# A change to a kernel

A Trainium2 kernel in Tile. Each change is traced through the code before it is run; then its result is given, and at the end why.

## The inputs

From the reference program:

~~~python
D_MODEL = 1024
BATCH = 1
SEQ = 512
DEPTH = 1
PLE_DIM = 256
N_HEADS = 8
HEAD_DIM = 64
N_KV_HEADS = 2
HEADS_PER_GROUP = N_HEADS // N_KV_HEADS
L_CMP = 32
D_STRIDE = 16
CMP_HIDDEN = 256
L_SLC = 64
N_SEL = 16
WINDOW = 512
Q_BLOCK = 128
N_BUCKETS = 32
MAX_EXACT = N_BUCKETS // 2
MAX_DISTANCE = 128
D_CONV = D_MODEL // 2
CONV_WIDTH = 31
D_FF = 2816
FFN_CONV_WIDTH = 3
EPS = 1e-6
NEG = -1e30
FORCE = 1e4
N_CONV_IN = 2 * D_CONV
N_Q = N_HEADS * HEAD_DIM
N_KV = 6 * N_KV_HEADS * HEAD_DIM
N_NSA_GATE = 3 * N_HEADS
N_MERGE = 2 * D_MODEL
N_IN = N_CONV_IN + N_Q + N_KV + N_NSA_GATE + N_MERGE
kernel_name = "hybrid_conformer_nsa_gated_block"
_first_inputs = setup_inputs
_narrow_inputs = setup_inputs
~~~

The reference program's inputs, by name, type and shape:

~~~text
x: float32 [1, 512, 1024]
p: float32 [1, 1, 512, 256]
rel_bias: float32 [32, 8]
norm_mix: float32 [1, 1024]
w_in: float32 [1, 1024, 4376]
conv_dw_w: float32 [1, 31, 512]
conv_dw_b: float32 [1, 512]
conv_ln_g: float32 [1, 512]
conv_ln_b: float32 [1, 512]
w_conv_out: float32 [1, 512, 1024]
cmp_pe_k: float32 [1, 32, 64]
cmp_pe_v: float32 [1, 32, 64]
w_ck1: float32 [1, 2048, 256]
w_ck2: float32 [1, 256, 64]
w_cv1: float32 [1, 2048, 256]
w_cv2: float32 [1, 256, 64]
w_attn_out: float32 [1, 512, 1024]
w_out: float32 [1, 1024, 1024]
norm_ffn: float32 [1, 1024]
w_up: float32 [1, 1024, 5632]
ffn_dw_w: float32 [1, 3, 5632]
ffn_dw_b: float32 [1, 5632]
w_down: float32 [1, 2816, 1024]
norm_ple: float32 [1, 1024]
w_ple_gate: float32 [1, 1024, 1024]
w_ple: float32 [1, 256, 1024]
norm_final: float32 [1024]
~~~

## The kernel

This version passes the check below. Parts that the changes do not touch are left out, as marked.

~~~python
import math
from contextlib import ExitStack
import numpy as np
import concourse.bass as bass
import concourse.tile as tile
from concourse import mybir
from concourse._compat import with_exitstack
F32 = mybir.dt.float32
F32R = mybir.dt.float32r
AF = mybir.ActivationFunctionType
ALU = mybir.AluOpType
AX = mybir.AxisListType
P = 128
S = 512
D = 1024
NT = S // P
KC = D // P
NH = 8
DH = 64
NG = 2
HPG = 4
NCMP = 31
L_CMP = 32
D_CONV = 512
CONV_W = 31
D_FF = 2816
NF = D_FF // P
PLE = 256
EPS = 1e-6
BIG = 1e30
ACT_SCALED = ((2,), (0,), (0, 1), (0, 1, 2))
N_BEFORE = 21
LATE = 2
PARTS = 2
X_AT = 6
CMP_AT = 9
Z_NAMES = "01cv2kKA3BCD"
SCORE_AT = {1: ((0, 1, 2, 3),), 2: ((0, 1), (2, 3)), 3: ((0, 1), (2,), (3,)), 4: ((0, 1), (2,), (3,), ())}
SCALE_AT = {1: ((0, 1, 2, 3),), 2: ((0, 1, 2, 3), ()), 3: ((0, 1), (2, 3), ()), 4: ((0, 2), (1, 3), (), ())}
CAT_WAIT = 1
TAPS_Z = (0.63, 0.63, 0.63, 0.63, 0.63, 0.63, 0.63, 0.63, 0.63, 0.63, 0.63, 0.71, 0.63, 0.63, 0.63, 0.63, 0.72, 0.72, 0.64, 0.7, 0.7, 0.7, 0.7, 0.7)
TAIL = (0, 0.41, 0.03, 0.41, 0.72, 0.86, 0.86, 0.72, 0.34, 0.36, 1.24, 0.86, 1.0, 0.86, 0.86, 0.86, 0.86, 0.86)
FILL = (2.0, 2.08, 2.08, 2.08, 2.08, 1.76, 1.8, 2.08, 1.29, 2.42, 2.42, 2.42, 2.42, 2.05, 2.09, 2.29, 1.86, 2.09)
N_STEPS = (1, 2, 3, 4)
ORDER = [(t, g, b) for t in (3, 2, 1, 0) for g in range(NG) for b in range(2)]
TAPS = (0.53, 0.94, 0.94, 0.94, 0.94, 0.9, 0.9, 0.9, 0.9, 2.1, 1.57, 2.63, 2.1, 0.7, 0.7, 0.7, 0.7, 0.74)
WARM = 3
WJ = 528
VL = 656
C_U = 0
C_Q = 1024
C_KV = 1536
C_NG = 2304
C_MG = 2328
def _t5_bucket(n):
    n = np.maximum(n, 0)
    nf = np.maximum(n, 16).astype(np.float32)
    large = 16 + (np.log(nf / np.float32(16)) / np.float32(math.log(8.0)) * np.float32(16)).astype(np.int32)
    return np.where(n < 16, n, np.minimum(large, 31))
def _constants():
    i = np.arange(VL)
    dist = 511 - i
    neg_onehot = np.zeros((33, VL), np.float32)
    bucket = np.where(dist >= 0, _t5_bucket(dist), 32)
    neg_onehot[bucket, i] = -1.0
    ident = np.eye(P, dtype=np.float32)
    cmask = (np.arange(P)[:, None] >= 16 * np.arange(8)[None, :] + 31).astype(np.float32)
    return neg_onehot, np.ascontiguousarray(np.concatenate([ident, cmask], axis=1))
@with_exitstack
def block_kernel(ctx: ExitStack, tc: tile.TileContext, x, p, rel_bias, norm_mix, w_in, conv_dw_w, conv_dw_b,
                 conv_ln_g, conv_ln_b, w_conv_out, cmp_pe_k, cmp_pe_v, w_ck1, w_ck2, w_cv1, w_cv2,
                 w_attn_out, w_out, norm_ffn, w_up, ffn_dw_w, ffn_dw_b, w_down, norm_ple, w_ple_gate,
                 w_ple, norm_final, neg_onehot, consts_in, out):
    nc = tc.nc
    pool = lambda name, bufs, **kw: ctx.enter_context(tc.tile_pool(name=name, bufs=bufs, **kw))
    cst = pool("cst", 1)
    sb = pool("sb", 1)
    psum = pool("psum", 1, space=bass.MemoryType.PSUM)
    dram = pool("dram", 1, space=bass.MemoryType.DRAM)
    PHASE_TAGS = (("A", "B", "VV", "W", "accX", "aT", "oT"),
                  ("x2", "hf", "ppT", "ple", "tt", "second", "gain"))
    phases = [tc.tile_pool(name=name, bufs=1, reuse_waits="tile") for name in ("mixers", "channels")]
    phase = [phases[0].__enter__(), None]
    def next_phase():
        phases[0].__exit__(None, None, None)
        phase[:] = None, ctx.enter_context(phases[1])
    ctx.enter_context(tc.manual_schedule())
    def ps(shape=(P, 512)):
        return psum.tile(list(shape), F32, name="ps", tag="ps", bufs=8)
    def work(name, shape, dtype=F32, tag=None, bufs=1):
        tag = tag or name
        home = next((p_ for p_, tags in zip(phase, PHASE_TAGS) if tag in tags), sb)
        return home.tile(list(shape), dtype, name=name, tag=tag, bufs=bufs)
    def f32(ap):
        return ap.bitcast(F32)
    def hi_of(dst, src, scale=1.0):
        nc.scalar.activation(dst, src, AF.Copy, scale=scale)
    def lo_of(dst, src, hi, engine=nc.vector):
        engine.tensor_tensor(dst, src, f32(hi), op=ALU.subtract)
    def cols(w, k0, nk, c0, n):
        return w[k0 * P:(k0 + nk) * P, c0:c0 + n].rearrange("(k p) n -> p k n", p=P)
    def mm_w(o, hl, j, cs, a_hi, a_lo, start, stop):
        nc.tensor.matmul(o, hl[:, 0, j, cs], a_hi, start=start, stop=False)
        nc.tensor.matmul(o, hl[:, 0, j, cs], a_lo, start=False, stop=False)
        nc.tensor.matmul(o, hl[:, 1, j, cs], a_hi, start=False, stop=stop)
    def mm_block(o, hl, j0, a, start):
        for k in range(4):
            nc.tensor.matmul(o, hl[:, 0, j0 + k, :], a[:, 0, k, :], start=start and k == 0, stop=False, skip_group_check=True)
            nc.tensor.matmul(o, hl[:, 0, j0 + k, :], a[:, 1, k, :], start=False, stop=False, skip_group_check=True)
            nc.tensor.matmul(o, hl[:, 1, j0 + k, :], a[:, 0, k, :], start=False, stop=k == 3, skip_group_check=True)
    def mm_a(o, a_hi, a_lo, w_hi, w_lo, start, stop):
        nc.tensor.matmul(o, a_hi, w_hi, start=start, stop=False)
        nc.tensor.matmul(o, a_hi, w_lo, start=False, stop=False)
        nc.tensor.matmul(o, a_lo, w_hi, start=False, stop=stop)
    pieces = []
    def z_piece(c0):
        pieces.append((("z", c0), [cols(w_in, 0, KC, c0, P)], KC, P, "whl"))
    def cmp_piece(kv, q):
        pieces.append((("cmp", kv, q), [cols((w_ck1, w_cv1)[kv], 4 * q, 4, 0, 256)], 4, 256, None))
    ple = {}
    def rows_pieces(name, w, ks):
        for n in range(2):
            for i in range(0, len(ks), 2):
                nk = len(ks[i:i + 2])
                pieces.append(((name, n, ks[i]), [cols(w, ks[i], nk, 512 * n, 512)], nk, 512, "whl"))
    def ple_piece(n):
        pieces.append((("ple", n), [cols(w_ple, 0, 2, 512 * n, 512)], 2, 512, "whl"))
    def glu_pieces(c):
        return [C_U + D_CONV + c * P, C_U + c * P]
    by_name = {"c": [C_KV], "v": [C_KV + P], "k": [C_KV + 2 * P], "K": [C_KV + 4 * P]}
    by_name.update({str(c): glu_pieces(c) for c in range(4)})
    by_name.update({"ABCD"[c]: [C_Q + c * P] for c in range(4)})
    Z_ORDER = [c0 for name in Z_NAMES for c0 in by_name[name]] + [C_MG + m * P for m in range(16)]
    CMP_AFTER = CMP_AT
    for i, c0 in enumerate(Z_ORDER):
        z_piece(c0)
        if CMP_AFTER <= i < CMP_AFTER + 8:
            cmp_piece((i - CMP_AFTER) // 4, (i - CMP_AFTER) % 4)
    MIX_ORDER = tuple((name, m2) for name in ("co", "ao") for m2 in range(4))
    for name, m2 in MIX_ORDER:
        w = w_conv_out if name == "co" else w_attn_out
        pieces.append(((name, m2), [cols(w, 0, 4, 256 * m2, 256)], 4, 256, "whl"))
    rows_pieces("out", w_out, list(range(KC)))
    def up_raw(f):
        pieces.append((("11raw", f), [cols(w_up, 0, KC, f * P, P)], KC, P, "first"))
        pieces.append((("22raw", f), [cols(w_up, 0, KC, (NF + f) * P, P)], KC, P, "second"))
    def up_sums(*names):
        for name, f in names:
            pieces.append(((name, f), None, 4 if name == "22" else KC, P, "add" if name in ("a", "b") else "sum"))
    FFN_GROUPS = ((0, 7), (7, 14), (14, NF))
    DOWN_IN = {f1 + 1: (f0, f1) for f0, f1 in FFN_GROUPS if f1 < NF}
    up_raw(0)
    up_sums(("a", 0), ("b", 0))
    up_raw(1)
    ple_piece(0)
    up_sums(("a", 1), ("11", 0), ("11", 1), ("t12", 0), ("t34", 0), ("b", 1), ("t12", 1), ("22", 0))
    for f in range(1, NF):
        if f + 1 < NF:
            up_raw(f + 1)
            up_sums(("a", f + 1), ("b", f + 1))
        if f + 2 < NF:
            up_sums(("11", f + 1))
        if f in DOWN_IN:
            f0, f1 = DOWN_IN[f]
            rows_pieces("down%d" % f0, w_down, list(range(f0, f1)))
        up_sums(("t34", f))
        if f + 2 < NF:
            up_sums(("t12", f + 1))
        if f + 2 == NF:
            up_sums(("11", f + 1))
        up_sums(("22", f))
        if f + 2 == NF:
            up_sums(("t12", f + 1))
    rows_pieces("down%d" % FFN_GROUPS[-1][0], w_down, list(range(*FFN_GROUPS[-1])))
    ple_piece(1)
    rows_pieces("gate", w_ple_gate, list(range(KC)))
    CUT = 4
    class Stream:
        limit, parts = CUT, 1
        adds = 1
        dmas = cuts = taken = raws = wholes = seconds = hls = call = 0
        def __init__(self):
            self.raw, self.hl, self.asked, self.stages = {}, {}, {}, []
            self.block, self.sums = {}, {}
            self.last, self.mark = None, work("mark", (P, 1))
        def pump(self, force=False, most=9):
            most += self.cuts
            while self.stages:
                self.work()
            while self.cuts < min(self.dmas, most) and (force or self.asked[self.cuts] < self.call):
                i = self.cuts
                key, _, a, b, tag = pieces[i]
                if tag in ("first", "second"):
                    self.blocks(key[1], self.raw[i], tag)
                    most += 1
                elif tag == "add":
                    if self.stages or not self.adds:
                        break
                    self.adds -= 1
                    self.add(*key)
                elif tag == "sum":
                    src, at = self.sums[key]
                    if self.hls >= self.limit or self.call < at:
                        break
                    hl = work("whl", (P, 2, a, b), F32R, tag="whl", bufs=CUT)
                    self.hl[i] = hl
                    self.cut(hl, src, a)
                    if key[0] == "22" and key[1] > 0:
                        self.last = f32(hl[:, 1, a - 1, b - 1:])
                    self.hls += 1
                    self.seconds -= key[0] == "22"
                    self.raws -= key[0] == "11"
                elif tag is not None:
                    if tag == "whl" and self.hls >= self.limit:
                        break
                    hl = work("whl", (P, 2, a, b), F32R, tag=tag, bufs=CUT if tag == "whl" else 1)
                    self.hl[i] = hl
                    self.cut(hl, self.raw[i], a)
                    if key == ("ple", 0):
                        self.last = f32(hl[:, 1, a - 1, b - 1:])
                    self.hls += tag == "whl"
                    self.raws -= key != ("ple", 0)
                self.cuts += 1
            while self.dmas < len(pieces):
                i = self.dmas
                key, srcs, a, b, tag = pieces[i]
                if tag in ("sum", "add"):
                    self.asked[i] = self.call
                    self.dmas += 1
                    continue
                if key == ("ple", 0):
                    ple[0] = work("ple", (P, NT, 512))
                    raw = ple[0][:, 2:4, :]
                else:
                    n, home, most = self.raws, "wraw", 2
                    if tag is None:
                        n, home = self.wholes, "pT"
                    elif tag == "second":
                        n, home = self.seconds, "second"
                        if key[1] > 1:
                            home, most = "second" if key[1] % 2 else "pT", 3 if 3 in hsum else n
                    if n == most:
                        break
                    raw = work("wraw", (P, a, b), tag=home, bufs=2)
                    self.raws += tag not in (None, "second")
                c = 0
                for src in srcs:
                    n = src.shape[-1]
                    nc.sync.dma_start(raw[:, :, c:c + n], src)
                    c += n
                self.raw[i], self.asked[i] = raw, self.call
                self.seconds += tag == "second"
                self.wholes += tag is None
                self.dmas += 1
            self.call += 1
        def blocks(self, f, raw, tag):
            for name, j in zip(("11", "21") if tag == "first" else ("12", "22"), (0, 4)):
                self.block[name, f] = raw[:, j:j + 4]
            if tag == "first":
                self.sums["11", f] = raw, self.call
            else:
                self.sums["22", f] = raw[:, 4:8], self.call
        def add(self, name, f):
            to = work("tt", (P, KC, P), tag="tt", bufs=3)
            at = lambda name: self.block[name, f]
            sub = lambda to, x_, y_: nc.gpsimd.tensor_tensor(to, x_, y_, op=ALU.subtract)
            if name == "a":
                t1, t2 = to[:, 0:4], to[:, 4:8]
                if self.last is not None:
                    nc.gpsimd.tensor_copy(self.mark, self.last)
                    self.last = None
                self.block["t2", f] = t2
                sub(t1, at("12"), at("11"))
                sub(t2, at("22"), t1)
                self.sums["t12", f] = to, self.call + 1
            else:
                sub(to[:, 4:8], at("21"), at("t2"))
                sub(to[:, 0:4], at("22"), at("12"))
                self.sums["t34", f] = to, self.call + 1
        def cut(self, hl, raw, a, engine=nc.vector):
            n = self.parts
            ks = [slice(a * j // n, a * (j + 1) // n) for j in range(n)]
            for j in range(n + 1):
                def stage(j=j):
                    if j < n:
                        hi_of(hl[:, 0, ks[j]], raw[:, ks[j]])
                    if j:
                        lo_of(hl[:, 1, ks[j - 1]], raw[:, ks[j - 1]], hl[:, 0, ks[j - 1]], engine)
                self.stages.append(stage)
            self.work()
        def work(self):
            if self.stages:
                self.stages.pop(0)()
        def take(self, *key):
            while pieces[self.taken][4] in ("first", "second", "add"):
                self.taken += 1
            i = self.taken
            assert pieces[i][0] == key, (pieces[i][0], key)
            if i >= self.cuts - 2:
                while self.stages:
                    self.work()
            self.taken += 1
            for _ in range(9):
                if self.cuts <= i:
                    self.pump(force=True)
                    while self.stages:
                        self.work()
            return self.hl[i] if pieces[i][4] is not None else self.raw[i]
        def done(self):
            self.hls -= 1
        def done_raw(self):
            self.wholes -= 1
    st = Stream()
    x_rows = x.rearrange("(t p) d -> t p d", p=P)
    xt = []
    def load_x(t):
        xt.append(work("xin", (P, D), tag="act", bufs=8))
        nc.sync.dma_start(xt[t], x_rows[t])
    def load_gain(g):
        gb = work("gain", (P, D), tag="gain") if phase[1] else work("gain", (P, D), tag="oT", bufs=2)
        nc.sync.dma_start(gb, bass.AP(tensor=g.tensor, offset=g.offset, ap=[[0, P], [1, D]]))
        return gb[:, 0:512], gb[:, 512:D]
    VNG = ((0, 3), (3, 3), (6, 2))
    vraw = work("vraw", (P, KC, 280), tag="B", bufs=2)
    def load_vng(k0, nk):
        nc.sync.dma_start(vraw[:, k0:k0 + nk, 0:P], cols(w_in, k0, nk, C_KV + 3 * P, P))
        nc.sync.dma_start(vraw[:, k0:k0 + nk, P:280], cols(w_in, k0, nk, C_KV + 5 * P, P + 24))
    grow = work("grow", (1, D), tag="act", bufs=8)
    nc.sync.dma_start(grow, norm_mix.unsqueeze(0))
    load_x(0)
    ci = cst.tile([P, P + 8], F32, name="ci")
    nc.sync.dma_start(ci, consts_in)
    ident = ci[:, :P]
    cmask = ci[:, P:P + 8]
    load_vng(*VNG[0])
    load_x(1)
    load_vng(*VNG[1])
    load_x(2)
    load_vng(*VNG[2])
    load_x(3)
    st.pump()
    sg = cst.tile([P, NT, 3 * NH], F32, name="sg")
    mhalf = cst.tile([P, 1], F32, name="mhalf")
    nc.gpsimd.memset(mhalf, -0.5)
    ones = work("ones", (1, P), tag="sc", bufs=2)
    nc.gpsimd.memset(ones, 1.0)
    gain = [ps(), ps()]
    for n in range(2):
        nc.tensor.matmul(gain[n], ones, grow[:, n * 512:(n + 1) * 512], start=True, stop=True)
    warm = ps()
    for _ in range(WARM):
        nc.tensor.matmul(warm[:, :P], ones, grow[:, 0:P], start=True, stop=True)
    nc.scalar.activation(sg[:, 0, 0:1], mhalf, AF.Sigmoid)
    class Norm:
        def __init__(self, row, gain):
            self.row, self.gain = row, gain
            self.ss = work("ss", (P, 3), tag="ss", bufs=8)
        def half(self, n):
            return self.row[:, n * 512:(n + 1) * 512]
        def square_sum(self, i, n):
            junk = work("junk", (P, 512), tag="tmp", bufs=3)
            nc.scalar.activation(junk, self.half(n), AF.Square, scale=D ** -0.5, accum_out=self.ss[:, i:i + 1])
        def first(self):
            self.square_sum(0, 0)
            nc.gpsimd.tensor_scalar(self.ss[:, 1:2], self.ss[:, 0:1], EPS, None, op0=ALU.add)
        def second(self):
            self.square_sum(2, 1)
            self.finish()
        def finish(self):
            ss = self.ss
            self.rs = work("rstd", (P, 1), tag="rstd", bufs=4)
            nc.gpsimd.tensor_tensor(self.rs, ss[:, 2:3], ss[:, 1:2], op=ALU.add)
            nc.gpsimd.tensor_tensor(self.rs, self.rs, mhalf, op=ALU.pow)
        def rows(self, halves=False):
            if halves:
                self.h = [work("hhalf", (P, 512), tag="S", bufs=8) for _ in range(2)]
            else:
                h = work("hrow", (P, 2, 512), tag="pT", bufs=2)
                self.h = [h[:, n] for n in range(2)]
            for n in range(2):
                nc.vector.scalar_tensor_tensor(self.h[n], self.half(n), self.rs, self.gain[n],
                                               op0=ALU.mult, op1=ALU.mult)
        def to_T(self, hT, t):
            for n in range(2):
                pt = ps((P, 4, P))
                for k in range(4):
                    nc.tensor.transpose(pt[:, k, :], self.h[n][:, k * P:(k + 1) * P], ident)
                ks, ts = slice(4 * n, 4 * n + 4), slice(t * P, (t + 1) * P)
                hi_of(hT[:, 0, ks, ts], pt)
                lo_of(hT[:, 1, ks, ts], pt, hT[:, 0, ks, ts])
    def vec_rows(name, parts):
        R = sum(a.shape[0] for a in parts)
# ... lines 393 to 397 left out
        v = cst.tile([P, R], F32, name=name)
        def turn():
            pt = ps((P, P))
            nc.tensor.transpose(pt[:, :R], nat[:R, :], ident[:R, :R])
            nc.vector.tensor_copy(v, pt[:, :R])
# ... lines 403 to 405 left out
    VV = work("VV", (P, NT, 2 * NG, 2, DH), F32R, tag="VV")
    vng_w, vng_o = [], {}
    def vng_cut(i, engine):
        k0, nk = VNG[i]
        hl = work("vhl", (P, 2, nk, 280), F32R, tag="whl", bufs=CUT)
        hi_of(hl[:, 0], vraw[:, k0:k0 + nk])
        engine.tensor_tensor(hl[:, 1], vraw[:, k0:k0 + nk], f32(hl[:, 0]), op=ALU.subtract)
        vng_w.append(hl)
        st.hls += 1
    def vng(t, *parts):
# ... lines 416 to 425 left out
        if 2 in parts:
# ... lines 427 to 429 left out
            lo_of(VV[:, t, :, 1, :], v, VV[:, t, :, 0, :])
    norms = [Norm(xt[t], gain) for t in range(NT)]
    def norm_in(t):
        norms[t].first()
        norms[t].second()
        norms[t].rows()
    rel = cst.tile([33, NH], F32, name="rel")
# ... lines 437 to 443 left out
    n0.first()
    h0 = work("hrow", (P, 2, 512), tag="pT", bufs=2)
    n0.h = [h0[:, n] for n in range(2)]
    nc.vector.tensor_tensor_reduce(n0.h[1], n0.half(1), n0.half(1), 1.0 / D, 0.0, op0=ALU.mult, op1=ALU.add,
# ... lines 448 to 454 left out
    norms[1].first()
    norms[1].second()
    norms[0].to_T(hT, 0)
    norms[1].rows()
    vng_cut(1, nc.vector)
    norms[2].first()
    norms[2].second()
    vng(0, 0)
    norms[1].to_T(hT, 1)
# ... lines 464 to 466 left out
    norms[3].first()
    norms[3].second()
    vng(0, 2)
    norms[2].to_T(hT, 2)
    norms[3].rows()
    vng(1, 0, 1, 2)
    norms[3].to_T(hT, 3)
    st.pump()
    vng(2, 0, 1, 2)
    turn_convw()
    turn_convv()
    vng(3, 0, 1, 2)
    half_gb = cst.tile([P, 8], F32, name="half_gb")
    nc.gpsimd.tensor_scalar(half_gb, convv[:, 4:12], 0.5, None, op0=ALU.mult)
    for _ in VNG:
        st.done()
    st.pump()
    W = work("W", (P, NH, WJ), tag="W")
    vdram = dram.tile([16, NH, VL], F32, name="vdram")
    def bias_table():
        vrow = work("vrow", (NH, VL), tag="act", bufs=8)
        for c0, c1 in ((0, 512), (512, VL)):
            pv = ps()
            nc.tensor.matmul(pv[:NH, :c1 - c0], rel, oh[:, c0:c1], start=True, stop=True)
            nc.scalar.activation(vrow[:, c0:c1], pv[:NH, :c1 - c0], AF.Copy)
        return vrow
    def bias_store(vrow):
        nc.sync.dma_start(vdram.rearrange("c h i -> h c i"), vrow.unsqueeze(1).to_broadcast([NH, 16, VL]))
    def bias_load():
        for a in range(0, P, 16):
            nc.sync.dma_start(W[a:a + 16], bass.AP(tensor=vdram.tensor, offset=vdram.offset + 127 - a,
                                                   ap=[[NH * VL - 1, 16], [VL, NH], [1, WJ]]))
            yield
    def z_chunk(c0, evac):
        st.pump()
        hl = st.take("z", c0)
        o = ps()
        for k in range(KC):
            mm_w(o, hl, k, slice(0, P), hT[:, 0, k, :], hT[:, 1, k, :], k == 0, k == KC - 1)
            if k % 2 == 1:
                st.work()
            yield
        st.done()
        evac(o)
    KQ = work("KQ", (P, 2, 2, NG, S), F32R, tag="B", bufs=2)
    QQ = work("QQ", (P, NH, S), F32R, tag="B", bufs=2)
    def k_evac(b, o):
        halves = (slice(0, DH), slice(DH, P))
        for g in range(NG):
            hi_of(KQ[halves[0], b, 0, g, :], o[halves[g], :])
        for g in range(NG):
            lo_of(KQ[halves[0], b, 1, g, :], o[halves[g], :], KQ[halves[0], b, 0, g, :])
        for part in range(2):
            for g in range(NG):
                hi_of(KQ[halves[1], b, part, g, :], f32(KQ[halves[0], b, part, g, :]))
    def q_evac(c, o):
        halves = (slice(0, DH), slice(DH, P))
        for r in range(2):
            hi_of(QQ[halves[0], 2 * c + r, :], o[halves[r], :], -0.125)
        for r in range(2):
            nc.vector.scalar_tensor_tensor(QQ[halves[1], 2 * c + r, :], o[halves[r], :], -0.125,
                                           f32(QQ[halves[0], 2 * c + r, :]), op0=ALU.mult, op1=ALU.subtract)
    KCt = cst.tile([P, 2, NG, 32], F32R, name="KCt")
    VC = cst.tile([32, NG, 2, DH], F32R, name="VC")
    nc.gpsimd.memset(f32(KCt), 0.0)
    nc.gpsimd.memset(f32(VC), 0.0)
    peT = cst.tile([P, 2, L_CMP], F32, name="peT")
    w2k = cst.tile([P, 2, 2, DH], F32, name="w2k")
    w2v = cst.tile([P, 2, DH], F32, name="w2v")
    def load_pe():
        pe_nat = work("pe_nat", (L_CMP, 2, NG, DH), tag="sc", bufs=2)
        for g in range(NG):
            nc.sync.dma_start(pe_nat[:, 0, g, :], cmp_pe_k)
            nc.sync.dma_start(pe_nat[:, 1, g, :], cmp_pe_v)
        return pe_nat
    def turn_pe(pe_nat):
        pe_ps = ps((P, 2, L_CMP))
        for kv in range(2):
            nc.tensor.transpose(pe_ps[:, kv, :], pe_nat[:, kv].rearrange("l g d -> l (g d)"), ident[:L_CMP, :L_CMP])
        nc.vector.tensor_copy(peT, pe_ps)
    def load_w2():
        for a in range(2):
            nc.sync.dma_start(w2k[:, :, a, :], w_ck2.rearrange("(k p) d -> p k d", p=P))
        nc.sync.dma_start(w2v, w_cv2.rearrange("(k p) d -> p k d", p=P))
    kpe, Xw = {}, {}
    def kpe_evac(kv, o):
        for ab in range(2):
            kp = work("kpe", (P, 512), tag="S", bufs=8)
            pe = peT[:, kv, 16 * ab:16 * ab + 16]
            nc.vector.tensor_tensor(kp.rearrange("p (c l) -> p c l", l=16), o.rearrange("p (c l) -> p c l", l=16),
                                    pe.unsqueeze(1).to_broadcast([P, 32, 16]), op=ALU.add)
            kpe[kv, ab] = kp
    def cmp_x(kv):
        Xw[kv] = []
        for ab in range(2):
            xa = work("X", (P, NG, S), tag="act", bufs=8)
            for g in range(NG):
                for r in range(2):
                    nc.sync.dma_start(xa[r * DH:(r + 1) * DH, g, 0:S - r], kpe[kv, ab][g * DH:(g + 1) * DH, r:S])
            Xw[kv].append(xa)
    hid_ps = {}
    def cmp_chunk(kv, q):
        if q == 0:
            hid_ps[kv] = [ps((P, NG, NCMP)) for _ in range(2)]
        st.pump()
        raw = st.take("cmp", kv, q)
        for jj in range(4):
# ... lines 574 to 581 left out
    def cmp_hidden(kv):
        hid[kv] = work("hid", (P, 2, 2 * NCMP), tag="sc", bufs=2)
        for hf in range(2):
            nc.scalar.activation(hid[kv][:, hf, :], hid_ps[kv][hf].rearrange("p g c -> p (g c)"), AF.Gelu_apprx_tanh)
    def cmp_k():
        o = ps((P, NG, NCMP))
        for hf in range(2):
            nc.tensor.matmul(o.rearrange("p g c -> p (g c)"), w2k[:, hf].rearrange("p a d -> p (a d)"),
                             hid[0][:, hf, :], start=hf == 0, stop=hf == 1)
        hi_of(KCt[:, 0, :, 0:NCMP], o)
        lo_of(KCt[:, 1, :, 0:NCMP], o, KCt[:, 0, :, 0:NCMP])
    def cmp_v():
        o = ps((NCMP, NG, DH))
        for g in range(NG):
            for hf in range(2):
                nc.tensor.matmul(o[:, g, :], hid[1][:, hf, g * NCMP:(g + 1) * NCMP], w2v[:, hf, :],
                                 start=hf == 0, stop=hf == 1)
        hi_of(VC[0:NCMP, :, 0, :], o)
        lo_of(VC[0:NCMP, :, 1, :], o, VC[0:NCMP, :, 0, :])
# ... lines 601 to 603 left out
    def gate_evac(c, o):
        s2[c] = work("s2", (P, 512), tag="tmp", bufs=3)
        nc.scalar.activation(s2[c], o, AF.Sigmoid)
    def conv_evac(c, o):
        while c >= 3 and len(conv_left(c - 3)):
            next(conv_pace.gen)
        a = work("aT", (P, CONV_W - 1 + S), tag="aT", bufs=3)
        nc.gpsimd.memset(a[:, :CONV_W - 1], 0.0)
        nc.vector.tensor_tensor(a[:, CONV_W - 1:], o, s2[c], op=ALU.mult)
        k = CONV_W - 1
        nc.scalar.activation(acc[:, c, :], a[:, k:k + S], AF.Identity, scale=convw[:, 4 * k + c:4 * k + c + 1],
                             bias=convv[:, c:c + 1])
        chains.append([(c, a, k) for k in range(CONV_W - 1)])
# ... lines 617 to 629 left out
    def conv_tail():
        pts, nrms, mvs, brs, ths = {}, {}, {}, {}, {}
        for s in range(NT + 2):
            t = s
            if t < NT:
                pts[t] = ps()
                for c in range(4):
# ... lines 637 to 642 left out
            t = s - 1
            if 0 <= t < NT:
                nrms[t] = work("nrm", (P, 512), tag="tmp", bufs=3)
                nb = work("bnb", (P, 1), tag="bnb", bufs=2)
# ... lines 647 to 651 left out
            t = s
            if t < NT:
                bst = work("bst", (P, 6), tag="bst", bufs=2)
                nc.vector.bn_stats(bst, pts[t])
# ... lines 656 to 673 left out
    def conv_left(c):
        return [1 for chain in chains for x_ in chain if x_[0] == c]
    mg = {}
    def mg_evac(m, o):
        if m % 2 == 0:
            mg[m // 2] = work("mg", (P, 2, 512), tag="act", bufs=8)
        nc.scalar.activation(mg[m // 2][:, m % 2, :], o, AF.Tanh, scale=0.5)
# ... lines 681 to 683 left out
    def part_hi(pt, n):
        n_pT[0] += 1
        if n_pT[0] % 3 == 0 and LATE == 2:
            a = work("pT", (P, 2, 512), F32R, tag="whl", bufs=CUT)
        else:
            a = work("pT", (P, 2, 512), F32R, tag="pT", bufs=2)
        hi_of(a[:n, 0, :], pt[:n])
        return a, lambda: lo_of(a[:n, 1, :], pt[:n], a[:n, 0, :])
    def pv_mm(po, v, a, n, start, stop):
        nc.tensor.matmul(po, v, a[:n, 0, :], start=start, stop=False)
        nc.tensor.matmul(po, v, a[:n, 1, :], start=False, stop=stop)
    def cmp_scores(t):
        n = 8 * t + 8
# ... lines 697 to 709 left out
    def cmp_probs(t):
        n = 8 * t + 8
        sc = sc_of[t]
        r = work("cr", (P, NH), tag="cr", bufs=2)
        nc.vector.tensor_reduce(r, sc[:, :, :n], axis=AX.X, op=ALU.add)
        nc.vector.reciprocal(r, r)
        nc.vector.tensor_tensor(r, r, sg[:, t, 0:3 * NH:3], op=ALU.mult)
        if t == 0:
            nc.vector.tensor_tensor(sc[:, :, :n], sc[:, :, :n], cmask.unsqueeze(1).to_broadcast([P, NH, n]), op=ALU.mult)
        nc.vector.tensor_tensor(sc[:, :, :n], sc[:, :, :n], r.unsqueeze(2).to_broadcast([P, NH, n]), op=ALU.mult)
    class Unit:
        def __init__(self, t, g, b):
            self.t, self.g, self.b, self.nk = t, g, b, (t + 1) * P
            self.m = work("am", (P, HPG), tag="am", bufs=4)
            self.sum = work("asum", (P, HPG), tag="asum", bufs=4)
            per = min(HPG, 512 // self.nk)
            self.n_s = HPG // per
            self.use_act = s_live[0] + self.n_s > 8
            if self.use_act:
                tiles = [work("S", (P, 2, 512), tag="act", bufs=8) for _ in range((self.n_s + 1) // 2)]
                halves = [x_[:, i, :] for x_ in tiles for i in range(2)]
            else:
                halves = [work("S", (P, 512), tag="S", bufs=8) for _ in range(self.n_s)]
                s_live[0] += self.n_s
            self.S = [halves[j // per][:, (j % per) * self.nk:(j % per + 1) * self.nk] for j in range(HPG)]
# ... lines 735 to 747 left out
        def expo(self, j):
            nc.scalar.activation(self.S[j], self.S[j], AF.Exp, scale=-1.0, bias=self.m[:, j:j + 1],
                                 accum_out=self.sum[:, j:j + 1])
        def ratio(self):
            self.r = work("ar", (P, HPG), tag="ar", bufs=4)
            s0 = self.g * HPG * 3 + 1 + self.b
            nc.vector.reciprocal(self.r, self.sum)
            nc.vector.tensor_tensor(self.r, self.r, sg[:, self.t, s0:s0 + 3 * HPG - 2:3], op=ALU.mult)
        def scale(self, j):
            if j in ACT_SCALED[self.t]:
                nc.scalar.activation(self.S[j], self.S[j], AF.Copy, scale=self.r[:, j:j + 1])
            else:
                nc.vector.tensor_scalar(self.S[j], self.S[j], self.r[:, j:j + 1], None, op0=ALU.mult)
        def turned(self, k):
            pt = ps()
            for j in range(HPG):
                nc.tensor.transpose(pt[:, j * P:(j + 1) * P], self.S[j][:, k * P:(k + 1) * P], ident)
            if k == self.t and not self.use_act:
                s_live[0] -= self.n_s
            return part_hi(pt, P)
        def pv(self, k, a):
            key = self.t, self.g
            first = key not in po_of
            if first:
                po_of[key] = ps()
            pv_mm(po_of[key], VV[:, k, self.b * NG + self.g].rearrange("p a d -> p (a d)"), a, P, first, False)
    s_live = [0]
    def cmp_turned(t, g):
        n = 8 * t + 8
        pt = ps()
        for j in range(HPG):
            nc.tensor.transpose(pt[:n, j * P:(j + 1) * P], sc_of[t][:, g * HPG + j, :n], ident)
        return part_hi(pt, n)
    def cmp_pv(t, g, a):
        n = 8 * t + 8
        pv_mm(po_of[t, g], VC[:n, g].rearrange("p a d -> p (a d)"), a, n, False, True)
    def o_evac(t, g):
        po = po_of[t, g]
        ts = slice(t * P, (t + 1) * P)
        tmp = work("otmp", (DH, 512), tag="tmp", bufs=3)
        nc.scalar.activation(tmp, po[DH:P, :], AF.Copy)
        for r in range(2):
            a = po[0:DH, :].rearrange("p (j q) -> p j q", q=P)[:, r::2, :]
            b_ = tmp.rearrange("p (j q) -> p j q", q=P)[:, r::2, :]
            nc.vector.tensor_tensor(oT[g][r * DH:(r + 1) * DH, :, ts], a, b_, op=ALU.add)
    def attention(order):
        units = [None] * len(order)
        cmp_seen, late = {}, []
        def step(place, fn=None):
            late.append(fn)
            yield place
            if len(late) > LATE:
                f = late.pop(0)
                if f:
                    f()
        def ahead(i):
            if i < len(order):
                units[i] = Unit(*order[i])
                t = order[i][0]
                if t not in cmp_seen:
                    cmp_seen[t] = i
                    cmp_scores(t)
        def close(i):
            if i < len(order):
                units[i].ratio()
                if cmp_seen[order[i][0]] == i:
                    cmp_probs(order[i][0])
# ... lines 815 to 824 left out
        exps = []
        for i, key in enumerate(order):
            t, g, b = key
            u = units[i]
            n = max(t + 1, N_STEPS[t])
# ... lines 830 to 832 left out
            for k in range(n):
                lo = fn = None
                if k <= t:
                    a, lo = u.turned(k)
                    fn = lambda u=u, k=k, a=a: u.pv(k, a)
                for unit, j in exps:
# ... lines 839 to 856 left out
                def fn(t=t, g=g, a=a):
                    cmp_pv(t, g, a)
                    o_evac(t, g)
# ... lines 860 to 862 left out
    class Pace:
        def __init__(self, gen, rate):
            self.gen, self.rate, self.credit, self.live = gen, rate, 0.0, True
        def __call__(self, n=1.0):
            self.credit += self.rate * n
            while self.live and self.credit >= 1:
                self.credit -= 1
                try:
                    next(self.gen)
                except StopIteration:
                    self.live = False
        def drain(self):
            while self.live:
                self.credit = 1
                self.rate = 0
                self()
    conv_pace = Pace(conv_steps(), 1.0)
    def run(gen):
        for _ in gen:
            conv_pace()
# ... lines 883 to 895 left out
    st.parts = PARTS
# ... lines 897 to 931 left out
    def part_conv():
        for c in range(4):
            hi_of(cat[:, 0, 0, c, :], acc[:, c, :])
            lo_of(cat[:, 0, 1, c, :], acc[:, c, :], cat[:, 0, 0, c, :])
    def mixer_out(name, kind, m2, done):
        st.pump()
        hl = st.take(name, m2)
        for mm in range(2):
# ... lines 940 to 948 left out
    def conv_done_(m, o):
        g_ = mg[m // 2][:, m % 2, :]
        nc.vector.scalar_tensor_tensor(g_, g_, 1.0, o, op0=ALU.add, op1=ALU.mult)
# ... lines 952 to 968 left out
    st.limit = CUT - 1 if LATE == 2 else CUT
# ... lines 970 to 977 left out
    st.limit, st.parts = CUT, 1
# ... lines 979 to 983 left out
    def attn_done(m, o):
        ysum[m] = work("t1", (P, 512), tag="S", bufs=8)
        nc.vector.scalar_tensor_tensor(ysum[m], mg[4 + m // 2][:, m % 2, :], 1.0, o, op0=ALU.add, op1=ALU.mult)
        nc.vector.tensor_tensor(ysum[m], ysum[m], mg[m // 2][:, m % 2, :], op=ALU.add)
    prows = []
    def load_p(tt):
        pr = work("prow", (P, 2, PLE), tag="tmp", bufs=3)
        nc.sync.dma_start(pr, p[2 * tt * P:2 * (tt + 1) * P, :].rearrange("(t p) e -> p t e", p=P))
        prows.append(pr)
    def p_parts(t):
        pt = ps((P, 2, P))
        for k in range(2):
            nc.tensor.transpose(pt[:, k, :], prows[t // 2][:, t % 2, k * P:(k + 1) * P], ident)
        ts = slice(t * P, (t + 1) * P)
        hi_of(ppT[:, 0, :, ts], pt)
        lo_of(ppT[:, 1, :, ts], pt, ppT[:, 0, :, ts])
    load_p(0)
    load_p(1)
    yT = {}
    for m2 in range(4):
        for _ in mixer_out("ao", 1, m2, attn_done):
            pass
        for m in (2 * m2, 2 * m2 + 1):
            yT[m] = work("y", (P, 2, 512), F32R, tag="act", bufs=8)
            hi_of(yT[m][:, 0], ysum[m], 0.5)
            nc.vector.scalar_tensor_tensor(yT[m][:, 1], ysum[m], 0.5, f32(yT[m][:, 0]), op0=ALU.mult, op1=ALU.subtract)
    next_phase()
    x2 = work("x2", (P, NT, D))
    ppT = work("ppT", (P, 2, 2, S), F32R)
    def rows_product(name, ks, a_of, done, late=None, filler=None, between=None, last=None, banks=None, order=range(NT),
                     cut_on=False):
        for n in range(2):
            o = [banks(n, t) if banks else ps() for t in range(NT)]
            def part(t, kk, hl):
                for j, k in enumerate(kk):
                    a_hi, a_lo = a_of(k, t)
                    mm_a(o[t], a_hi, a_lo, hl[:, 0, j, :], hl[:, 1, j, :], k == ks[0], k == ks[-1])
            hls = []
            for i in range(0, len(ks), 2):
                kk = ks[i:i + 2]
                st.pump()
                hl = st.take(name, n, ks[i])
                hls.append((kk, hl))
                if n == 0 or late is None:
                    for t in range(NT):
                        part(t, kk, hl)
                        if late is None and kk[-1] == ks[-1]:
                            done(t, n, o[t])
                        st.work()
                    st.done()
            if late is None:
                continue
            if n == 0:
                if name != "gate" and not cut_on:
                    st.pump()
                for t in range(NT):
                    done(t, n, o[t])
                    if name != "gate" and not cut_on and t == 1:
                        st.work()
                continue
            if between:
                between()
            before = None
            for t in order:
                if t == NT - 1 and last:
                    last(hls, o[t])
                    break
                for i, (kk, hl) in enumerate(hls):
                    part(t, kk, hl)
                    st.work()
                    if t == NT - 1:
                        st.done()
                        if i < 2 and not cut_on:
                            st.pump()
                    if cut_on and before is not None:
                        late(before, i)
                done(t, n, o[t])
                if cut_on:
                    st.pump(most=1 if t % 2 else 9)
                elif before is not None:
                    late(before)
                before = t
            if filler:
                filler()
            if not last and not cut_on:
                late(NT - 1)
    def ple_half(n):
        hl = st.take("ple", n)
        if n:
            ple[n] = work("ple", (P, NT, 512), tag="hf", bufs=7)
        for t in range(NT):
            ts = slice(t * P, (t + 1) * P)
            o = ps()
            for k in range(2):
                mm_a(o, ppT[:, 0, k, ts], ppT[:, 1, k, ts], hl[:, 0, k, :], hl[:, 1, k, :], k == 0, k == 1)
            nc.scalar.activation(ple[n][:, t, :], o, AF.Copy, scale=0.5)
        st.done()
    def residual(t, n, o, gain):
        xs = x2[:, t, n * 512:(n + 1) * 512]
        nc.vector.tensor_tensor(xs, o, xs, op=ALU.add)
        if gain is None:
            return
        if n == 0:
            norms[t] = Norm(x2[:, t, :], gain)
            norms[t].first()
        else:
            norms[t].second()
            if gain is not gain_f:
                norms[t].rows()
    hf, hsum = {}, {}
    EVERY = ("s1", "s2", "s3", "s4", "a22")
    def row_sums(t):
        if t < 2:
            return
        a11, a12, a21, a22 = *norms[t - 2].h, *norms[t].h
        s12, s34 = [work("hsum", (P, 2, 512), tag="pT", bufs=2) for _ in range(2)]
        s1, s2, s3, s4 = s12[:, 0], s12[:, 1], s34[:, 0], s34[:, 1]
        hsum[t] = s1, s2, s3, s4
        nc.vector.tensor_tensor(s1, a21, a22, op=ALU.add)
        st.work()
        nc.vector.tensor_tensor(s2, s1, a11, op=ALU.subtract)
        nc.vector.tensor_tensor(s3, a11, a21, op=ALU.subtract)
        nc.gpsimd.tensor_tensor(s4, a12, s2, op=ALU.subtract)
    def turn_halves(t, names):
        src_of = dict(zip(EVERY, (*hsum[t], norms[t].h[1]))) if t >= 2 else \
            dict(zip(("a11", "a12"), norms[t].h))
        for name in names if t >= 2 else ("a11", "a12"):
            src = src_of[name]
            if name not in hf:
                hf[name] = work("hf", (P, 2, 4, 256), F32R, tag="hf", bufs=7)
            pt = ps((P, 4, P))
            for k in range(4):
                nc.tensor.transpose(pt[:, k, :], src[:, k * P:(k + 1) * P], ident)
            ts = slice(t % 2 * P, t % 2 * P + P)
            hi_of(hf[name][:, 0, :, ts], pt)
            lo_of(hf[name][:, 1, :, ts], pt, hf[name][:, 0, :, ts])
    def fw(k, c):
        return ffnw[k // 2][:, (k % 2) * 44 + c:(k % 2) * 44 + c + 1]
    gates, values = [ps(), ps()], [ps(), ps()]
    LO, HI = slice(0, 256), slice(256, 512)
    act, first = {}, {}
    class Pair:
        def __init__(self, f):
            self.f, self.gate, self.value = f, gates[f % 2], values[f % 2]
            self.b1 = self.t12 = None
        def m1(self):
            self.first = ps()
            self.b1 = self.b1 or st.take("11", self.f)
            mm_block(self.first[:, LO], self.b1, 0, hf["a11"], True)
        def seed_value(self):
            nc.scalar.activation(self.value[:, HI], self.first[:, LO], AF.Copy)
        def seed_gate(self):
            nc.scalar.activation(self.gate[:, LO], self.first[:, LO], AF.Copy)
        def take_t12(self):
            if self.t12 is None:
                self.t12 = st.take("t12", self.f)
                return lambda: None
            return st.done
        def m5(self):
            used = self.take_t12()
            o = ps()
            mm_block(o[:, LO], self.t12, 0, hf["s1"], True)
            used()
            self.m5_ = work("m5", (P, 256), tag="sc", bufs=2)
            nc.scalar.activation(self.m5_, o[:, LO], AF.Copy)
        def m6(self):
            used = self.take_t12()
            mm_block(self.value[:, HI], self.t12, 4, hf["s2"], False)
            used()
            nc.scalar.activation(self.value[:, LO], self.value[:, HI], AF.Copy)
        def m2(self):
            mm_block(self.gate[:, LO], self.b1, 4, hf["a12"], False)
            st.done()
        def m7(self):
            self.t34 = st.take("t34", self.f)
            mm_block(self.value[:, HI], self.t34, 0, hf["s3"], False)
            nc.scalar.activation(self.gate[:, HI], self.value[:, HI], AF.Copy)
        def m3(self):
            b22 = st.take("22", self.f)
            mm_block(self.value[:, LO], b22, 0, hf["s4"], False)
            st.done()
        def m4(self):
            mm_block(self.gate[:, HI], self.t34, 4, hf["a22"], False)
            st.done()
        def taps(self, u, o, c):
            for k in (1, 0):
                d = 2 - k
                nc.vector.scalar_tensor_tensor(u[:, d:], o[:, :S - d], fw(k, c), u[:, d:], op0=ALU.mult, op1=ALU.add)
        def after(self):
            f, c = self.f, NF + self.f
            uv, ug = [work(name, (P, 512), tag="S", bufs=8) for name in ("uv", "ug")]
            v = self.value
            halves = lambda a: a.rearrange("p (h t) -> p h t", h=2)
            nc.vector.tensor_tensor(halves(v), halves(v), self.m5_.unsqueeze(1).broadcast_to((P, 2, 256)),
                                    op=ALU.add)
            yield
            yield
            yield
            nc.scalar.activation(ug, self.gate, AF.Identity, scale=fw(2, f), bias=fw(3, f))
            yield
            nc.scalar.activation(uv, v, AF.Identity, scale=fw(2, c), bias=fw(3, c))
            yield
            self.taps(ug, self.gate, f)
            yield
            self.taps(uv, v, c)
            nc.scalar.activation(self.gate, ug, AF.Gelu_apprx_tanh)
            yield
            o = uv if f + 1 in DOWN_IN or f >= NF - 2 else ps()
            nc.vector.tensor_tensor(o, self.gate, uv, op=ALU.mult)
            a = act[f] = work("a", (P, 2, 512), F32R, tag="act", bufs=8)
            hi_of(a[:, 0], o)
            yield
            lo_of(a[:, 1], o, a[:, 0])
    gain_f = load_gain(norm_ffn)
    for t in range(NT):
        p_parts(t)
    for t in range(NT):
        nc.sync.dma_start(x2[:, t, :], x_rows[t])
    pairs = {}
    def ready(t):
        norms[t].rows(halves=True)
        row_sums(t)
    def out_done(t, n, o):
        residual(t, n, o, gain_f)
        if n and t != 3:
            ready(t)
        if n and t == 0:
            st.adds = 2
    TURNS = {(0, 2): (0, ()), (2, 3): (2, ("s1", "s2")), (1, 2): (2, ("s3", "s4", "a22")), (1, 3): (1, ())}
    def out_late(t, i):
        if (t, i) in TURNS:
            turn_halves(*TURNS[t, i])
        if t == 1 and i != 2:
            st.pump(most=1)
    def before_last():
        ready(3)
        st.adds = len(pieces)
        ple_half(0)
        st.pump(most=1)
        pairs[0] = Pair(0)
        pairs[0].m1()
        turn_halves(3, ("s1",))
        st.work()
        pairs[0].seed_value()
        pairs[0].seed_gate()
        pairs[1] = Pair(1)
        pairs[1].m1()
        turn_halves(3, ("s2",))
        pairs[1].seed_value()
        pairs[1].seed_gate()
        st.pump(most=1)
    rows_product("out", list(range(KC)),
                 lambda k, t: (yT[k][:, 0, t * P:(t + 1) * P], yT[k][:, 1, t * P:(t + 1) * P]),
                 out_done, out_late, before_last,
                 banks=lambda n, t: (gates + values)[t] if n else ps(), order=(0, 2, 1, 3), cut_on=True)
    tails = []
    def step():
        for tail in list(tails):
            if next(tail, tails) is tails:
                tails.remove(tail)
    def slot(product, then=None, cut=True):
        product()
        if then:
            then()
        st.work()
        if cut:
            st.pump()
        step()
    def down(f0, f1, gain, *late, **kw):
        rows_product("down%d" % f0, list(range(f0, f1)),
                     lambda k, t: (act[k][:, 0, t * P:(t + 1) * P], act[k][:, 1, t * P:(t + 1) * P]),
                     lambda t, n, o: residual(t, n, o, gain), *late, **kw)
    def drain():
        while tails:
            step()
    for f in range(NF):
        this, coming = pairs[f], pairs.get(f + 1)
        if f == 0:
            slot(this.m5)
            turn_halves(3, ("s3",))
            slot(coming.m2)
            slot(this.m6)
            turn_halves(3, ("s4",))
            slot(this.m2)
            slot(this.m7)
            turn_halves(3, ("a22",))
            slot(coming.m5)
        else:
            cut = f not in DOWN_IN
            slot(this.m6, cut=cut)
            if f > 1:
                slot(this.m2, cut=cut and f + 1 < NF)
            else:
                step()
            if f + 1 < NF:
                coming = pairs[f + 1] = Pair(f + 1)
            if f in DOWN_IN:
                coming.b1 = st.take("11", f + 1)
                step()
                step()
                st.pump(most=1)
                step()
                st.work()
                drain()
                down(*DOWN_IN[f], None)
            if f + 2 < NF:
                slot(coming.m1)
            else:
                step()
            slot(this.m7)
            slot(coming.m5 if f + 2 < NF else coming.m1 if f + 1 < NF else this.m5)
        tails.append(this.after())
        slot(this.m3, coming.seed_value if 0 < f < NF - 1 else None)
        slot(this.m4, coming.seed_gate if 0 < f < NF - 1 else None)
    drain()
    gain_p = load_gain(norm_ple)
    hpT = [work("hpT", (P, 2, KC, P), F32R, tag="hf", bufs=7) for t in range(NT)]
    down(*FFN_GROUPS[-1], gain_p, lambda t: norms[t].to_T(hpT[t], 0), lambda: ple_half(1))
    gain_o = load_gain(norm_final)
    out_rows = out.rearrange("(t p) d -> t p d", p=P)
    sig = {}
    def gate(t, c0, c1, o):
        s_ = work("pg", (P, 512), tag="S", bufs=8)[:, :c1 - c0]
        nc.scalar.activation(s_, o, AF.Tanh, scale=0.5)
        nc.vector.scalar_tensor_tensor(s_, s_, 1.0, ple[c0 // 512][:, t, c0 % 512:c0 % 512 + c1 - c0], op0=ALU.add, op1=ALU.mult)
        nc.vector.tensor_tensor(x2[:, t, c0:c1], x2[:, t, c0:c1], s_, op=ALU.add)
    def gate_done(t, n, o):
        gate(t, n * 512, n * 512 + 512, o)
        if n == 0:
            norms[t] = Norm(x2[:, t, :], gain_o)
        else:
            norms[t].square_sum(2, 1)
            finish(t)
    def finish(t):
        norms[t].finish()
        nc.vector.tensor_tensor(x2[:, t, 512:], x2[:, t, 512:], gain_o[1], op=ALU.mult)
        nc.scalar.activation(x2[:, t, 0:512], x2[:, t, 0:512], AF.Copy, scale=norms[t].rs)
        nc.vector.tensor_scalar(x2[:, t, 512:], x2[:, t, 512:], norms[t].rs, None, op0=ALU.mult)
        nc.sync.dma_start(out_rows[t, :, 512:], x2[:, t, 512:])
        nc.sync.dma_start(out_rows[t, :, 0:512], x2[:, t, 0:512])
    def gate_last(hls, o):
        t = NT - 1
        ss = norms[t].ss
        for h in range(2):
            oh_ = o[:, 0:256] if h == 0 else ps((P, 256))
            for kk, hl in hls:
                for j, k in enumerate(kk):
                    ts, cs = slice(t * P, (t + 1) * P), slice(256 * h, 256 * h + 256)
                    mm_a(oh_, hpT[t][:, 0, k, :], hpT[t][:, 1, k, :], hl[:, 0, j, cs], hl[:, 1, j, cs], k == 0, k == KC - 1)
            c0 = 512 + 256 * h
            gate(t, c0, c0 + 256, oh_)
        for h in range(2):
            c0 = 512 + 256 * h
            junk = work("junk", (P, 512), tag="tmp", bufs=3)[:, :256]
            nc.scalar.activation(junk, x2[:, t, c0:c0 + 256], AF.Square, scale=D ** -0.5, accum_out=ss[:, 2 * h:2 * h + 1])
            if h == 0:
                nc.gpsimd.tensor_tensor(ss[:, 1:2], ss[:, 1:2], ss[:, 0:1], op=ALU.add)
        finish(t)
    def gate_first():
        for t in range(NT):
            norms[t].first()
            nc.vector.tensor_tensor(x2[:, t, 0:512], x2[:, t, 0:512], gain_o[0], op=ALU.mult)
    rows_product("gate", list(range(KC)),
                 lambda k, t: (hpT[t][:, 0, k, :], hpT[t][:, 1, k, :]), gate_done,
                 lambda t: None, None, gate_first, gate_last)
_INS = ["x", "p", "rel_bias", "norm_mix", "w_in", "conv_dw_w", "conv_dw_b", "conv_ln_g", "conv_ln_b", "w_conv_out",
        "cmp_pe_k", "cmp_pe_v", "w_ck1", "w_ck2", "w_cv1", "w_cv2", "w_attn_out", "w_out", "norm_ffn", "w_up",
        "ffn_dw_w", "ffn_dw_b", "w_down", "norm_ple", "w_ple_gate", "w_ple", "norm_final"]
_LAYERED = set(_INS) - {"x", "p", "rel_bias", "norm_final"}
def kernel(**inputs):
    import concourse.bacc as bacc
    from concourse.bass_utils import run_bass_kernel_spmd
    nc = bacc.Bacc("TRN2", target_bir_lowering=False, num_devices=1, dynamic_dma_scratch_size=1024)
    arrays, args = {}, {}
    for name in _INS:
# ... lines 1359 to 1365 left out
    for name, a in arrays.items():
        args[name[3:]] = nc.dram_tensor(name, a.shape, mybir.dt.from_np(a.dtype), kind="ExternalInput").ap()
    args["out"] = nc.dram_tensor("out_0", (S, D), F32, kind="ExternalOutput").ap()
# ... lines 1369 to 1373 left out
~~~

## The check

Each version is built for the chip and then run in the instruction-level simulator with its race detector on. The run must end, and the outputs must be finite and agree with the reference within bounds. A version can fail by a data race, a semaphore race, a deadlock, NaN or inf, wrong values, a read of memory that it has not written, or a refusal by the build. The simulator fills memory that was never written with NaN and refuses most reads of bytes that still belong to an earlier tile. Tile gives a tile its slot at its first write; tiles of one tag take their slots in the order in which the code first writes them, while other ready work may be reordered; a deadlock over slots is found when the kernel is built.

## Change 1, to the kernel above

~~~diff
--- before.py
+++ after.py
@@ -178,6 +178,7 @@
     class Stream:
         limit, parts = CUT, 1
         adds = 1
+        turned = False
         dmas = cuts = taken = raws = wholes = seconds = hls = call = 0
         def __init__(self):
             self.raw, self.hl, self.asked, self.stages = {}, {}, {}, []
@@ -238,7 +239,7 @@
                     elif tag == "second":
                         n, home = self.seconds, "second"
                         if key[1] > 1:
-                            home, most = "second" if key[1] % 2 else "pT", 3 if 3 in hsum else n
+                            home, most = "second" if key[1] % 2 else "pT", 3 if self.turned else n
                     if n == most:
                         break
                     raw = work("wraw", (P, a, b), tag=home, bufs=2)
@@ -1100,8 +1101,11 @@
         s1, s2, s3, s4 = s12[:, 0], s12[:, 1], s34[:, 0], s34[:, 1]
         hsum[t] = s1, s2, s3, s4
         nc.vector.tensor_tensor(s1, a21, a22, op=ALU.add)
-        st.work()
+        if t == NT - 1:
+            st.pump(most=1)
         nc.vector.tensor_tensor(s2, s1, a11, op=ALU.subtract)
+        if t == NT - 1:
+            st.work()
         nc.vector.tensor_tensor(s3, a11, a21, op=ALU.subtract)
         nc.gpsimd.tensor_tensor(s4, a12, s2, op=ALU.subtract)
     def turn_halves(t, names):
@@ -1219,16 +1223,15 @@
         ready(3)
         st.adds = len(pieces)
         ple_half(0)
-        st.pump(most=1)
         pairs[0] = Pair(0)
         pairs[0].m1()
         turn_halves(3, ("s1",))
-        st.work()
         pairs[0].seed_value()
         pairs[0].seed_gate()
         pairs[1] = Pair(1)
         pairs[1].m1()
         turn_halves(3, ("s2",))
+        st.turned = True
         pairs[1].seed_value()
         pairs[1].seed_gate()
         st.pump(most=1)
~~~

### Trace

1. Hunks in order.
   - `turned = False` is a Python flag on `Stream`.
   - The DMA limit for `22raw` with f > 1 (tag `pT` for even f, `second` for odd) is 3 if `self.turned`, instead of `3 in hsum`.
   - `row_sums`: `st.work()` after s1 is removed. For t = 3, `st.pump(most=1)` comes before s2 and `st.work()` after it; tags `whl`, `wraw`.
   - `before_last`: the pump after `ple_half(0)` and the `st.work()` after the s1 turn go; `st.turned = True` follows the s2 turn.

2. When does `before_last` run? It is the sixth positional argument of `rows_product`, so it is `filler`, after t = 3 in order (0, 2, 1, 3). The four `out` n = 1 pieces hold hls = 4 until t = 3, where each `st.done()` frees one.

3. Stream state up to there. With hls = 4 the cuts stop at `("ple", 0)`, after a0, b0 and the blocks of f = 0 and 1. At t = 3, `late(1, i)` pumps at i = 0, 1 and 3.
   - i = 0: hls 3, ple0 cut, hls 4. Its lo goes out at i = 1's `st.work()`.
   - i = 1: hls 3, a1 added (adds 1 to 0, if a0 preceded `st.adds = 2`).
   - i = 2, 3: hls 1, then `11`,0 cut: hls 2, raws 1, and `11raw`,2 takes a `wraw` slot (raws 2).
   - `st.pump(most=1)` after `done`: lo of `11`,0; `11`,1 cut, hls 3, raws 1.

4. The new pump in `row_sums(3)`. It first drains lo of `11`,1, then reaches `t12`,0: hls 3 < 4 and its source was made by a0, so hi is issued and hls becomes 4. The `whl` rotation is ple0, `11`,0, `11`,1, `t12`,0, so this slot held the last `out` piece, whose final readers are the t = 3 matmuls already emitted. `st.work()` after s2 issues the lo. No stage is left over.

5. Could ACT, DVE and PE wait in a ring here? Hi on ACT needs the a0 tile (GpSimd, early) and the t = 3 matmuls. Lo on DVE needs that hi. s1 and s2 need `norms[3].h` and `norms[1].h`, already written, and the old `pT` slot, whose s1/s2 turns for t = 2 were emitted at (2, 3). None of these depends on s2 or on later PE work, so the chain ends.

6. Does the pump put a `pT` write between s12 and s34? `hsum[3]` is already set, so the old test would have admitted `22raw`,2 ahead of s3's first write. Now `self.turned` is False, so `most = n` and `if n == most: break` stops it. First writes of `pT` are s12(2), s34(2), s12(3), s34(3), `22raw`,2.

7. After `turned`: the last pump of `before_last` sees seconds = 2, limit 3, and issues `22raw`,2 into s12(3)'s slot. Readers of s1 and s2 are the two turns, s2's own read of s1, and s4 on GpSimd, all earlier in the code. The SP queue may wait on them, and none of them needs that DMA. `11raw`,3 follows (raws 1 to 2, slot of `11raw`,1, whose hi and lo are emitted). `22raw`,3 finds seconds = 3 and stops. f = 4 later goes to s34(3)'s slot, after the s3 and s4 turns.

8. Is `take` still satisfied? `ple_half(0)` takes ple0, complete, and `done` gives hls 3. `take("11", 0)` and `take("11", 1)` find cuts past them; the second drains an empty stage list. The final pump cuts `t34`,0 into ple0's slot: hls 4. That matches the old total (2, then 3, then 4), and the pump count is unchanged, so the `at` values compare alike. The f = 0 slots continue: b1 is added, `t12`,1 waits for `coming.m2`'s `st.done()`. b1 is the fourth `tt` tile and reuses a0's, whose readers, b0 and the `t12`,0 cut, are both emitted.

9. What if a0 had used one of the two adds, leaving a1 unadded? The new pump precedes `st.adds = len(pieces)` and would break at a1. `take("11", 0)` then pumps with `force=True` and drains the stages, so the pieces still come in order.

10. The removed `st.work()` for t = 2: any stage remaining is drained by the pump after `done`, or by `take` when `i >= self.cuts - 2`. At that point the `whl` cuts are blocked at ple0, so the list is empty.

11. The name: `st.turned` belongs to `Stream`, while `Unit.turned` is another class's method. No operand is new. Parts of `mixer_out` and `vec_rows` are left out; none is touched.

12. Weighing: the riskiest access is the `22raw`,2 DMA into `pT` around the s12/s34 sums. `3 if self.turned else n` closes it, with the flag set after both turns. No fault was found; the forecast is a pass.

Verdict before the run: it passes the check (chance of passing: 90 in 100).

### Result

The version passed the check.

## Why change 1 passed

A near version deadlocked:

~~~text
DeadlockException: Deadlock detected!
Tile wraw_3765 (needed by I-3766, InstDMACopy from kernel.py::249) is waiting for a slot of tag 'wraw' (without tag= or offset=, a tile's tag is its name) of pool 'sb' (bufs=2); all of that tag's slots are held by wraw_3518, wraw_3742.
Tile hsum_3758 (needed by I-3770, InstTensorTensor from kernel.py::1109) is waiting for a slot of tag 'pT' of pool 'sb' (bufs=2); all of that tag's slots are held by hsum_3757, wraw_3763.
If the tiles on a line above must be live at the same time, raise bufs= for their tag or give some of them another tag.
  line 1370, in kernel: with tile.TileContext(nc) as tc:
~~~

From that version to this one:

~~~diff
--- before.py
+++ after.py
@@ -179,4 +179,5 @@
         limit, parts = CUT, 1
         adds = 1
+        turned = False
         dmas = cuts = taken = raws = wholes = seconds = hls = call = 0
         def __init__(self):
@@ -239,5 +240,5 @@
                         n, home = self.seconds, "second"
                         if key[1] > 1:
-                            home, most = "second" if key[1] % 2 else "pT", 3 if 3 in hsum else n
+                            home, most = "second" if key[1] % 2 else "pT", 3 if self.turned else n
                     if n == most:
                         break
@@ -1231,4 +1232,5 @@
         pairs[1].m1()
         turn_halves(3, ("s2",))
+        st.turned = True
         pairs[1].seed_value()
         pairs[1].seed_gate()
~~~

The weak place is the pump that now runs inside `row_sums(3)`, after `hsum[t] = s1, s2, s3, s4` and before s3 is first written. `tag="pT"` has two slots. s12 holds one, and s34 gets the other only at its first write.

With the old test `3 if 3 in hsum else n`, that pump sees key 3 and may issue `22raw`,2 into `pT`. The near version did this: the message has s34 (`hsum_3758`) waiting while `hsum_3757` and `wraw_3763` hold the slots. Neither can be freed. s12 is still to be read by s4, which writes into s34, and `22raw`,2 is released only by later work such as the a2 and b2 sums, which follow s4 on GpSimd. The line for `wraw_3765` is likely `11raw`,3 waiting for the slot of `11raw`,1 (`wraw_3518`), whose remaining reader b1 also comes after s4.

Here `st.turned` is False during that pump, so the limit equals `n` and `if n == most:` breaks. The flag turns True after `turn_halves(3, ("s2",))`, when s34 has its slot and every reader of s12 has been emitted. The deciding rule, a slot at first write in code order, comes from the check's description. A simulator pass settles nothing about the chip.

The trace in hindsight. The forecast was right. Step 6 decided it: the early pump meets `hsum[3]` already set, and the false flag makes the loop break before `22raw`,2 takes a `pT` slot. The near version's message confirms that danger.

Step 7 is incomplete at "whose hi and lo are emitted": b1 also reads `11raw`,1 through `at("21")` and comes later. That is harmless here, since b1 does not need `11raw`,3.

The condition in step 3, "if a0 preceded", and the alternative in step 9 are likely settled by the near version. Its `wraw` wait, likely `11raw`,3, needs `raws` at 1, so `11`,1 was already cut and a1 already added. No step rested on left-out lines.

To carry over. When a prefetch call moves between a tile's `tile()` call and its first write, check whether its gate tests the Python name or the write. A load of the same tag can take the slot first and deadlock the build.
